# A change to a kernel

A Trainium2 kernel in raw Bass for eight cores. Each change is traced through the code before it is run; then its result is given, and at the end why.

## The inputs

From the reference program:

~~~python
D_MODEL = 2048
BATCH = 2
SEQ = 4096
DEPTH = 1
HEAD_DIM = 128
N_HEADS_DIL = 8
D_DIL = N_HEADS_DIL * HEAD_DIM
DIL_PATTERNS = ((128, 1), (512, 4), (2048, 16))
BLOCK = 128
N_GROUPS_SG = 4
SG_CHUNK = 128
SG_GROUP_DIM = 128
D_SG = N_GROUPS_SG * SG_GROUP_DIM
N_HEADS_MEM = 4
D_MEM_ATTN = N_HEADS_MEM * HEAD_DIM
N_MEM = 256
D_MIX = D_DIL + D_SG + D_MEM_ATTN
D_IN_PROJ = 3 * D_DIL + 2 * D_SG + D_MEM_ATTN
N_BUCKETS = 32
MAX_DISTANCE = 2048
D_FF = -(-(8 * D_MODEL) // (3 * 256)) * 256
DEEPNORM_ALPHA = (2 * DEPTH) ** 0.25
DEEPNORM_BETA = (8 * DEPTH) ** -0.25
LN_EPS = 1e-5
kernel_name = "hybrid_dilated_sgmlp_memxattn_deepnorm_block"
def setup_inputs(seed: int = 0) -> dict:
    key = jax.random.key(seed)
    ks = jax.random.split(key, 20)
    n = jax.random.normal
    f32 = jnp.float32
    return {
        "x": n(ks[0], (BATCH, SEQ, D_MODEL), f32),
        "mem": n(ks[1], (BATCH, N_MEM, D_MODEL), f32),
        "w_in": n(ks[2], (DEPTH, D_MODEL, D_IN_PROJ), f32) * D_MODEL ** -0.5,
        "rel_bias": n(ks[3], (N_BUCKETS, N_HEADS_DIL), f32) * 0.5,
        "sg_ln_g": 1.0 + 0.02 * n(ks[4], (DEPTH, D_SG), f32),
        "sg_ln_b": 0.02 * n(ks[5], (DEPTH, D_SG), f32),
        "w_spatial": n(ks[6], (DEPTH, N_GROUPS_SG, SG_CHUNK, SG_CHUNK), f32) * SG_CHUNK ** -0.5,
        "b_spatial": 1.0 + 0.02 * n(ks[7], (DEPTH, N_GROUPS_SG, SG_CHUNK), f32),
        "w_mem_kv": n(ks[8], (DEPTH, D_MODEL, 2 * D_MEM_ATTN), f32) * D_MODEL ** -0.5,
        "w_out": n(ks[9], (DEPTH, D_MIX, D_MODEL), f32) * (D_MIX ** -0.5 * DEEPNORM_BETA),
        "ln1_g": 1.0 + 0.02 * n(ks[10], (DEPTH, D_MODEL), f32),
        "ln1_b": 0.02 * n(ks[11], (DEPTH, D_MODEL), f32),
        "w_gate": n(ks[12], (DEPTH, D_MODEL, D_FF), f32) * D_MODEL ** -0.5,
        "w_up": n(ks[13], (DEPTH, D_MODEL, D_FF), f32) * D_MODEL ** -0.5,
        "w_down": n(ks[14], (DEPTH, D_FF, D_MODEL), f32) * (D_FF ** -0.5 * DEEPNORM_BETA),
        "ln2_g": 1.0 + 0.02 * n(ks[15], (DEPTH, D_MODEL), f32),
        "ln2_b": 0.02 * n(ks[16], (DEPTH, D_MODEL), f32),
    }
~~~

## The kernel

This version passes the check below. Parts that the changes do not touch are left out, as marked.

~~~python
import contextlib
import math
import numpy as np
import concourse.bass as bass
import concourse.mybir as mybir
from concourse.bass_utils import run_bass_kernel_spmd
F32 = mybir.dt.float32
BF16 = mybir.dt.bfloat16
AF = mybir.ActivationFunctionType
ALU = mybir.AluOpType
K = 1024
NF = 44
ALPHA = float(2.0 ** 0.25)
SCALE = float(128.0 ** -0.5)
LN_EPS = 1e-5
TZROW = 128 * 385 + 128
SBUF_BASE = 16512
GROW = 384
VOWN, VR1H, VR4H, V16A = 0, 1, 2, 3
NVST = 12
KS = [range(0, 1), range(1, 2)] + [range(2 * i, 2 * i + 2) for i in range(1, 7)] + [range(14, 15), range(15, 16)]
KG = [range(4 * i, 4 * i + 4) for i in range(4)]
KA = list(range(8, 16)) + list(range(7))
KB = KA + [7]
MEM_OF = {0: [0, 1], 1: [2], 2: [3], 3: [4], 4: [5], 5: [6], 6: [7], 7: []}
GU_ORDER = [(f, tb) for tb in range(2) for f in range(3)] + [(f, tb) for f in range(3, NF) for tb in range(2)]
DN_ORDER = ([(c, t) for c in range(6) for t in range(8)] + [(6, 0), (6, 1), (7, 0), (7, 1)]
            + [(c, t) for t in range(2, 8) for c in (6, 7)])
OWN_T = list(range(16, 24))
HALO_T = list(range(15, -1, -1))
NORM_AT = {1: 0, 3: 1, 6: 2, 8: 3, 11: 4, 13: 5, 15: 6, 18: 7}
V_ORDER = [(p, t) for p in range(4) for t in OWN_T] + [(p, t) for p in range(4) for t in HALO_T]
V_SEQ = {pt: n for n, pt in enumerate(V_ORDER)}
def head_units(h):
    units = [("r1", i) for i in range(4)] + [("r4", i) for i in range(4)] + [("r16", i) for i in range(4)]
    for j, i in enumerate(MEM_OF[h]):
        units.insert(6 + 4 * j, ("mem", i))
    return units
LAG = 2
SEQ = [(h,) + u for h in range(8) for u in head_units(h)]
def feed_plan(groups, n):
    left, pos, plan = len(groups), 0, []
    end = {g: i for i, g in enumerate(groups)}
    for i in range(2 * n):
        m = -(-left // max(2 * n - 1 - i, 1))
        plan.append((m, sorted((g for g, e in end.items() if pos <= e < pos + m), key=end.get)))
        pos, left = pos + m, left - m
    return [plan[2 * i:2 * i + 2] for i in range(n)]
def unit_buffers():
    st_n = pt_n = 0
    st_of, pt_of, st_prev, pt_prev, st_last, pt_last = {}, {}, {}, {}, {}, {}
    for h in range(8):
        for u in head_units(h):
            key = (h,) + u
            if u[0] != "mem":
                st_of[key] = st_n % 2
                st_prev[key] = st_last.get(st_n % 2)
                st_last[st_n % 2] = key
                st_n += 1
            slots = []
            for _ in range(2 if u[0] == "mem" else 1):
                slots.append(pt_n % 4)
                pt_n += 1
# ... lines 64 to 68 left out
def cols(t, start, step, n):
    return t[:, start:start + step * (n - 1) + 1:step]
def build_program():
    nc = bass.Bass("TRN2", target_bir_lowering=False)
    def din(name, shape):
        return nc.dram_tensor(name, shape, F32, kind="ExternalInput")
# ... lines 75 to 80 left out
    d_winqk = din("winqk", [8, 128, 16 * 256])
    d_winv = din("winv", [4, 128, 16 * 256])
    d_winsg = din("winsg", [4, 128, 16 * 256])
    d_wkv = din("wkv", [4, 128, 16 * 256])
    d_wout = din("wout", [4, 128, 16 * 512])
# ... lines 86 to 99 left out
    d_out = nc.dram_tensor("out", [1024, 2048], F32, kind="ExternalOutput")
    d_g = nc.dram_tensor("gtab", [1, 24 * GROW], F32)
    d_tz = nc.dram_tensor("tz", [1, 24 * TZROW], F32)
    d_vd = nc.dram_tensor("vd", [4, 3072 * 256], BF16)
    d_x1 = nc.dram_tensor("x1d", [1024, 2048], F32)
    d_wdb = nc.dram_tensor("wdb", [128, NF * 256], BF16)
    d_wob = nc.dram_tensor("wob", [4, 128, 16 * 512], BF16)
    def bcast_rows(handle, n):
        return bass.AP(handle, 0, [[0, 128], [1, n]])
    def piece(handle, i):
        return handle.ap()[i].rearrange("p (k c) -> p k c", c=256)
    def A(name, shape, dt, off):
        return nc.alloc_sbuf_tensor_at(name, shape, dt, offset=SBUF_BASE + int(off))
# ... lines 113 to 115 left out
    ocatT = A("ocatT", [128, 16, 1024], BF16, 96 * K)
    ring = [A(f"ring{i}", [128, 16, 256], BF16, (128 + 8 * i) * K) for i in range(4)]
    def headset(b, off):
        return dict(QT=A(f"QT{b}", [128, 1024], BF16, off), Q16=A(f"QS{b}", [128, 16, 64], BF16, off + 2 * K),
                    KN=A(f"KN{b}", [128, 1536], BF16, off + 4 * K), KH=A(f"KH{b}", [128, 16, 128], BF16, off + 7 * K),
                    KO=A(f"KO{b}", [128, 16, 64], BF16, off + 11 * K))
# ... lines 122 to 183 left out
    def sg_of(n):
        return (sge if n < 6 else sgt)[n % 2]
    def hT_ap(f, cs):
        return hTa[:, f, cs] if f < 32 else hTb[:, f - 32, cs]
    def Yc(c):
        return Y0[:, :, :] if c == 0 else Y1[:, c - 1, :, :] if c < 5 else Y5[:, :, :]
    def y_pieces(t):
        return ((Y1[:, :, t, :], 256, 4), (Y5[:, t:t + 1, :], 1280, 1), (Y0[:, t:t + 1, :], 0, 1),
                (Yr[t % 4][:, :].rearrange("p (c d) -> p c d", d=256), 1536, 2))
    def Yt(c, t):
        return Yc(c)[:, t, :] if c < 6 else Yr[t % 4][:, (c - 6) * 256:(c - 5) * 256]
    def xtile(k, t):
        if t < 16:
            return xTh[:, t // 4, k, (t % 4) * 128:(t % 4 + 1) * 128]
        return xTo[:, k, (t - 16) * 128:(t - 15) * 128]
# ... lines 199 to 202 left out
    def slots_of(n):
        h = SEQ[n][0]
        return plans[h][n - sum(len(head_units(x)) for x in range(h))]
    def unit_index(n):
        return n - sum(len(head_units(x)) for x in range(SEQ[n][0]))
    def head_ends(n):
        return n + 1 == len(SEQ) or SEQ[n + 1][0] != SEQ[n][0]
    def qk_names(h):
        own = [("q", h, 0), ("q", h, 1), ("ko", h, 0), ("ko", h, 1)]
        halo = [("kh", h, tb) for tb in ((3, 2, 1, 0) if h < 7 else (3, 0, 1, 2))]
        return halo + own if h == 7 else own + halo
    def by_dve(name):
        if name[0] == "v":
            return V_SEQ[name[1:]] % 2 == 0
        if name[0] == "km":
            return name[1] % 2 == 0
        if name[0] == "vm":
            return name[2] % 2 == 0
        return name[0] in ("ko", "kh") and name[2] in ((0,) if name[0] == "ko" else (3, 1))
    with contextlib.ExitStack() as st:
        psf = [st.enter_context(nc.psum_tensor(f"psf{i}", [128, 512], F32)) for i in range(8)]
        def sem(name):
            return st.enter_context(nc.semaphore(name))
        full = [sem(f"full{b}") for b in range(8)]
        free = [sem(f"free{b}") for b in range(8)]
        p0_in = [sem(f"p0_in{s}") for s in range(10)]
        ring_in = [sem(f"ring_in{i}") for i in range(4)]
        xth_in = [sem(f"xth_in{i}") for i in range(4)]
        c0_in, c1_in, c2_in, ln1g_in, ln1b_in, ln2_in = sem("c0_in"), sem("c1_in"), sem("c2_in"), sem("ln1g_in"), sem("ln1b_in"), sem("ln2_in")
        vg_in = [sem(f"vg_in{s}") for s in range(4)]
        mem_in, kvs_in = sem("mem_in"), [sem("kvs_in0"), sem("kvs_in1")]
        g_out, tz_out = sem("g_out"), sem("tz_out")
        vst_out = [sem(f"vst_out{i}") for i in range(NVST)]
        v1_in, v4_in, v16_in = sem("v1_in"), sem("v4_in"), sem("v16_in")
        t1_in, t4_in, t16_in = sem("t1_in"), sem("t4_in"), sem("t16_in")
        wo_in, wob_out = [sem(f"wo_in{c}") for c in range(4)], sem("wob_out")
        xc0_in, xr_in = sem("xc0_in"), [sem(f"xr_in{i}") for i in range(3)]
        x1_out = [sem(f"x1_out{t}") for t in range(8)]
        wdb_out, wd7_in = sem("wdb_out"), [sem(f"wd7_in{i}") for i in range(4)]
        gu_in, wd_in = [sem(f"gu_in{i}") for i in range(3)], [sem("wd_in0"), sem("wd_in1")]
        y_in, out_done = [sem(f"y_in{c}") for c in range(6)], sem("out_done")
        yr_in, yr_out = [sem(f"yr_in{i}") for i in range(4)], [sem(f"yr_out{i}") for i in range(4)]
        consts = sem("consts")
        sg_var, sg_std, vln_ready, mixed = sem("sg_var"), sem("sg_std"), sem("vln_ready"), sem("mixed")
        t16o_set = sem("t16o_set")
        u_ready, vg_ready = sem("u_ready"), sem("vg_ready")
        p_ready = [sem(f"p_ready{i}") for i in range(4)]
        rdm_ready, rden, normed = sem("rdm_ready"), sem("rden"), sem("normed")
        ln1_var, ln1_std, x1_piece, xb_piece = sem("ln1_var"), sem("ln1_std"), sem("x1_piece"), sem("xb_piece")
        ln2_var, ln2_std, y_piece = sem("ln2_var"), sem("ln2_std"), sem("y_piece")
        dve_step, act_step = sem("dve_step"), sem("act_step")
        PS = {}
        def bank(name):
            return psf[PS[name][0]]
        def wait_full(e, name):
            e.wait_ge(full[PS[name][0]], PS[name][1])
        def wait_free(e, name):
            e.wait_ge(free[PS[name][0]], PS[name][1])
        p_nth, p_n = {}, [0] * 4
        for h in range(8):
            for u in head_units(h):
                if u[0] != "mem":
                    s = pt_of[(h,) + u][0]
                    p_n[s] += 1
                    p_nth[(h,) + u] = p_n[s]
        with nc.Block() as block:
            @block.tensor
            def _(e):
                def begin(name):
                    n = len(PS)
                    PS[name] = (n % 8, n // 8 + 1)
                    if n >= 8:
                        e.wait_ge(free[n % 8], n // 8)
                    return psf[n % 8]
                GT = [(g, tb) for g in range(4) for tb in range(2)]
# ... lines 278 to 282 left out
                        if s % 5 < 4:
                            for k in KS[s]:
                                for g, tb in GT:
                                    e.matmul(bank(("u", half, g, tb))[:, :], lhsT=uw[:, k, g * 128:(g + 1) * 128],
                                             rhs=xTo[:, k, tb * 512:(tb + 1) * 512], start=(k == 8 * half), stop=False)
                        else:
                            for g, tb in GT:
                                for k in KS[s]:
                                    ins = e.matmul(bank(("u", half, g, tb))[:, :], lhsT=uw[:, k, g * 128:(g + 1) * 128],
                                                   rhs=xTo[:, k, tb * 512:(tb + 1) * 512], start=False, stop=(k == 8 * half + 7))
                                ins.then_inc(full[PS["u", half, g, tb][0]], 1)
                def vg_half(half):
                    for s in range(2):
                        e.wait_ge(vg_in[2 * half + s], 32)
                        for t in range(8):
                            ps = begin(("vg", half, t)) if s == 0 else bank(("vg", half, t))
                            for k in KG[2 * half + s]:
                                ins = e.matmul(ps[:, :], lhsT=xTo[:, k, t * 128:(t + 1) * 128], rhs=wsg[:, k, :],
                                               start=(k == 8 * half), stop=(k == 8 * half + 7))
                            if s == 1:
                                ins.then_inc(full[PS["vg", half, t][0]], 1)
                for half in range(2):
                    u_half(half)
                    vg_half(half)
                def group(name, lhs, rhs, width=512, n=16):
                    ps = begin(name)
                    for k in range(n):
                        ins = e.matmul(ps[:, 0:width], lhsT=lhs(k), rhs=rhs(k), start=(k == 0), stop=(k == n - 1))
                    ins.then_inc(full[PS[name][0]], 1)
                def v_group(p, t):
                    group(("v", p, t), lambda k: xtile(k, t), lambda k: ring[p][:, k, :], 256)
                def mix_group(i):
                    g, half = i // 2, i % 2
                    pv = begin(("mix", i))[:, :].rearrange("p (c i) -> p c i", i=128)
                    e.wait_ge(vln_ready, 4 * half + 4)
                    for ch in range(4):
                        ins = e.matmul(pv[:, ch, :], lhsT=vln[:, 4 * half + ch, g * 128:(g + 1) * 128], rhs=wsTm[:, g, :],
                                       start=True, stop=True)
                    ins.then_inc(full[PS["mix", i][0]], 1)
                for p in range(4):
                    e.wait_ge(ring_in[p], 16)
                    if p == 1:
                        e.wait_ge(consts, 3)
                        for r in range(3):
                            ps = begin(("rel", r))
                            e.matmul(ps[:, 0:384], lhsT=relrep[:, :, :].rearrange("p a h -> p (a h)"), rhs=ohs[:, r, :],
                                     start=True, stop=True).then_inc(full[PS["rel", r][0]], 1)
                    if p == 2:
                        e.wait_ge(consts, 4)
                    for j, t in enumerate(OWN_T):
                        v_group(p, t)
                        if p >= 2 and j % 2 == 1:
                            mix_group(2 * (j // 2) + (p - 2))
                def halo_values(p):
                    for t in HALO_T:
                        if p == 0 and t % 4 == 3:
                            e.wait_ge(xth_in[t // 4], 32)
                        v_group(p, t)
                def qm_groups(heads, slot, loads):
                    e.wait_ge(ring_in[slot], 16 * loads)
                    for h in heads:
                        for tb in range(2):
                            group(("qm", h, tb), lambda k: ring[slot][:, k, (h % 2) * 128:(h % 2 + 1) * 128],
                                  lambda k: xTo[:, k, tb * 512:(tb + 1) * 512])
                halo_values(0)
                halo_values(1)
                e.wait_ge(mem_in, 16)
                for h in range(4):
                    if h % 2 == 0:
                        e.wait_ge(kvs_in[h // 2], 16)
                    group(("km", h), lambda k: kvs[h // 2][:, k, (h % 2) * 128:(h % 2 + 1) * 128], lambda k: memTb[:, k, :], 256)
                halo_values(2)
                for pi in range(2):
                    e.wait_ge(kvs_in[pi], 32)
                    for mt in range(2):
                        group(("vm", pi, mt), lambda k: memTb[:, k, mt * 128:(mt + 1) * 128], lambda k: kvs[pi][:, k, :], 256)
                qm_groups((0, 1), 1, 2)
                halo_values(3)
                qm_groups((2, 3), 2, 2)
                def qk_feed(h):
                    e.wait_ge(ring_in[h % 2], 16 * (h // 2 + (2 if h % 2 == 0 else 3)))
                    sl = ring[h % 2]
                    for name in qk_names(h):
                        c0 = 0 if name[0] == "q" else 128
                        ps = begin(name)
                        for k in range(16):
                            rhs = xTh[:, name[2], k, :] if name[0] == "kh" else xTo[:, k, name[2] * 512:(name[2] + 1) * 512]
                            ins = e.matmul(ps[:, :], lhsT=sl[:, k, c0:c0 + 128], rhs=rhs, start=(k == 0), stop=(k == 15))
                            if k == 15:
                                ins.then_inc(full[PS[name][0]], 1)
                            yield
                def wo0_feed():
                    e.wait_ge(wo_in[0], 32)
                    e.wait_ge(mixed, 8)
                    wait_free(e, ("mn", 7))
                    for t, k in WO0:
                        ps = begin(("wo0", t)) if k == KA[0] else bank(("wo0", t))
                        stop = k == (6 if t >= 2 else 5)
                        if t == 2 and k == 6:
                            e.wait_ge(normed, 7)
                        ins = e.matmul(ps[:, :], lhsT=ocatT[:, k, t * 128:(t + 1) * 128], rhs=woc[0][:, k, :],
                                       start=(k == KA[0]), stop=stop)
                        if stop:
                            ins.then_inc(full[PS["wo0", t][0]], 1)
                        yield
                def scores(h, kind, i):
                    H = hs[h % 2]
                    QT, KN, Q16, KH, KO = H["QT"], H["KN"], H["Q16"], H["KH"], H["KO"]
                    if kind == "mem":
                        hm, tb = i // 2, i % 2
                        wait_free(e, ("qm", hm, tb))
                        if i == 0:
                            wait_free(e, ("km", 3))
# ... lines 396 to 503 left out
                def wo_mm(c, t, ps, j):
                    k = KB[j]
                    ins = e.matmul(ps[:, :], lhsT=ocatT[:, k, t * 128:(t + 1) * 128], rhs=woc[c][:, k, :],
                                   start=(j == 0), stop=(j == 15))
                    if j == 15:
                        ins.then_inc(full[PS["wo", t, c][0]], 1)
                def transposes(t):
                    e.wait_ge(xb_piece, 3 * t + 3)
                    for half in range(2):
                        pb = begin(("tr", t, half))[:, :].bitcast(BF16)
                        for kk in range(8):
                            k = half * 8 + kk
                            ins = e.transpose(out=pb[:, kk * 128:(kk + 1) * 128], in_=xb[t % 2][:, k * 128:(k + 1) * 128],
                                              identity=identb[:, :])
                        ins.then_inc(full[PS["tr", t, half][0]], 1)
                def wo_c0(t):
                    ps = begin(("wo0b", t))
                    if t < 2:
                        e.matmul(ps[:, :], lhsT=ocatT[:, 6, t * 128:(t + 1) * 128], rhs=woc[0][:, 6, :], start=True, stop=False)
                    e.matmul(ps[:, :], lhsT=ocatT[:, 7, t * 128:(t + 1) * 128], rhs=woc[0][:, 7, :],
                             start=(t >= 2), stop=True).then_inc(full[PS["wo0b", t][0]], 1)
# ... lines 525 to 549 left out
                for n, (f, tb) in enumerate(GU_ORDER):
# ... lines 551 to 555 left out
                    w = gu[f % 3]
                    group(("gate", f, tb), lambda k: w[:, k, 0:128], lambda k: x1T[:, k, tb * 512:(tb + 1) * 512])
                    if n == 1:
                        transposes(6)
                    group(("up", f, tb), lambda k: w[:, k, 128:256], lambda k: x1T[:, k, tb * 512:(tb + 1) * 512])
                    if n == 2:
                        transposes(7)
# ... lines 563 to 575 left out
            def _(e):
                steps = 0
                GT = [(g, tb) for g in range(4) for tb in range(2)]
                def u_ap(g, tb):
                    return uT[:, g, tb * 512:(tb + 1) * 512]
                for g, tb in GT:
                    name = ("u", 0, g, tb)
                    wait_full(e, name)
                    e.copy(out=u_ap(g, tb), in_=bank(name)[:, :]).then_inc(free[PS[name][0]], 1)
                for t in range(8):
                    name = ("vg", 0, t)
                    wait_full(e, name)
                    e.copy(out=vg[:, t, :], in_=bank(name)[:, :]).then_inc(free[PS[name][0]], 1)
                for g, tb in GT:
                    wait_free(e, ("u", 1, g, tb))
                    e.activation(out=u_ap(g, tb), in_=u_ap(g, tb), func=AF.Gelu_apprx_tanh).then_inc(u_ready, 1)
                for t in range(8):
                    wait_free(e, ("vg", 1, t))
                    e.activation(out=vg[:, t, :], in_=vg[:, t, :], func=AF.Gelu_apprx_tanh).then_inc(vg_ready, 1)
                def v_evac(p, t):
                    n = V_SEQ[p, t]
                    if n % 2 == 0:
                        return
                    name = ("v", p, t)
                    wait_full(e, name)
                    if n >= NVST:
                        e.wait_ge(vst_out[n % NVST], 16 * (n // NVST))
                    e.copy(out=vst[n % NVST][:, :], in_=bank(name)[:, 0:256]).then_inc(free[PS[name][0]], 1)
                for p in range(4):
                    for j, t in enumerate(OWN_T):
                        v_evac(p, t)
                        if 8 * p + j in NORM_AT:
                            c = NORM_AT[8 * p + j]
                            e.wait_ge(sg_var, c + 1)
                            e.sqrt(out=mv_b[:, c, 2:3], in_=mv_b[:, c, 2:3]).then_inc(sg_std, 1)
                def repeat_table(r, n):
                    e.dma_start(out=bass.AP(d_tz, r * TZROW, [[TZROW, n], [385, 128], [1, 384]]),
                                in_=bass.AP(d_g, r * GROW, [[GROW, n], [0, 128], [1, 384]])).then_inc(tz_out, 16)
                def qm_evacs(heads):
                    for h in heads:
                        for tb in range(2):
                            name = ("qm", h, tb)
                            wait_full(e, name)
                            e.mul(out=ocatT[:, 12 + h, tb * 512:(tb + 1) * 512], in_=bank(name)[:, :],
                                  mul=SCALE).then_inc(free[PS[name][0]], 1)
                for p in range(2):
                    for t in HALO_T:
                        v_evac(p, t)
                e.wait_ge(g_out, 16)
                repeat_table(0, 6)
                for h in (1, 3):
                    name = ("km", h)
                    wait_full(e, name)
                    e.copy(out=KmT[:, h, :], in_=bank(name)[:, 0:256]).then_inc(free[PS[name][0]], 1)
                for t in HALO_T:
                    v_evac(2, t)
                for pi in range(2):
                    name = ("vm", pi, 1)
                    wait_full(e, name)
                    e.copy(out=Vm[:, 1, pi * 256:(pi + 1) * 256], in_=bank(name)[:, 0:256]).then_inc(free[PS[name][0]], 1)
                qm_evacs((0, 1))
                for t in HALO_T:
                    v_evac(3, t)
                qm_evacs((2, 3))
                def qk_evac(name):
                    kind, h, tb = name
                    if kind != "q" and by_dve(name):
                        return
                    H = hs[h % 2]
                    ps = bank(name)
                    wait_full(e, name)
                    by_16 = ps[:, :].rearrange("p (i c) -> p c i", c=16)
                    if kind == "q":
                        e.mul(out=H["QT"][:, tb * 512:(tb + 1) * 512], in_=ps[:, :], mul=SCALE)
                        ins = e.mul(out=H["Q16"][:, :, 32 * tb:32 * tb + 32], in_=by_16, mul=SCALE)
                    elif kind == "ko":
                        e.copy(out=H["KN"][:, 512 + tb * 512:1024 + tb * 512], in_=ps[:, :])
                        ins = e.copy(out=H["KO"][:, :, 32 * tb:32 * tb + 32], in_=by_16)
                    else:
                        ins = e.copy(out=H["KH"][:, :, 32 * tb:32 * tb + 32], in_=by_16)
                    ins.then_inc(free[PS[name][0]], 1)
                def free_probabilities(key):
                    for was in pt_prev[key]:
                        if was is not None:
                            wait_full(e, ("mn", was[2]) if was[1] == "mem" else ("pv",) + was)
                def exps(h, kind, i):
                    key = (h, kind, i)
                    free_probabilities(key)
                    if kind == "mem":
                        for m in range(2):
                            name = ("ms", i, m)
                            wait_full(e, name)
                            e.activation(out=pTt[pt_of[key][m]][:, :], in_=bank(name)[:, :],
                                         func=AF.Exp).then_inc(free[PS[name][0]], 1)
                        return
                    s = pt_of[key][0]
                    if key == (0, "r1", 0):
                        for b in range(NVST):
                            e.wait_ge(vst_out[b], 16 * 8)
                    wait_free(e, ("S",) + key)
                    e.activation(out=pTt[s][:, :], in_=stt[st_of[key]][:, :], func=AF.Exp).then_inc(p_ready[s], 1)
                def weighted_evac(h, kind, i):
                    if kind == "mem":
                        wait_full(e, ("md", i))
                        if i >= 1:
                            wait_free(e, ("mn", i - 1))
                        e.activation(out=rdm[:, :], in_=bank(("md", i))[:, :], func=AF.Ln).then_inc(free[PS["md", i][0]], 1)
                        wait_free(e, ("md", i))
                        e.activation(out=rdm[:, :], in_=rdm[:, :], func=AF.Exp, scale=-1.0).then_inc(rdm_ready, 1)
                    elif kind == "r1" and i % 2 == 1:
                        name = ("pv", h, kind, i)
                        wait_full(e, name)
                        if h >= 1:
                            e.wait_ge(normed, h)
                        e.copy(out=acc[:, :, 256 * i:256 * i + 256],
                               in_=bank(name)[:, :].rearrange("p (a q) -> p a q", a=2)).then_inc(free[PS[name][0]], 1)
                def finish(n, steps):
                    h = SEQ[n][0]
                    weighted_evac(*SEQ[n])
                    if head_ends(n):
                        wait_free(e, ("pv", h, "r16", 3))
                        e.activation(out=acc[:, 1, :], in_=acc[:, 1, :], func=AF.Ln).then_inc(act_step, 1)
                        steps += 1
                        e.wait_ge(act_step, steps)
                        e.activation(out=acc[:, 1, :], in_=acc[:, 1, :], func=AF.Exp, scale=-1.0).then_inc(rden, 1)
                    return steps
                for name in qk_names(0):
                    qk_evac(name)
                for n, u in enumerate(SEQ):
                    exps(*u)
                    if n == 2:
                        repeat_table(6, 18)
                    for s in range(2):
                        if u[0] < 7:
                            for g in slots_of(n)[s][1]:
                                qk_evac(qk_names(u[0] + 1)[g])
                        if s == 0 and n >= LAG:
                            steps = finish(n - LAG, steps)
                for n in range(len(SEQ) - LAG, len(SEQ)):
                    steps = finish(n, steps)
                def ln1_copies(t):
                    if t >= 2:
                        wait_full(e, ("tr", t - 2, 1))
                    for i, (cs, src) in enumerate(((slice(0, 512), xc0[:, t, :]), (slice(512, 1280), xr[t % 3][:, 0:768]),
                                                   (slice(1280, 2048), xr[t % 3][:, 768:1536]))):
                        e.wait_ge(x1_piece, 3 * t + i + 1)
                        e.copy(out=xb[t % 2][:, cs], in_=src).then_inc(xb_piece, 1)
                def transposed(t):
                    for half in range(2):
                        name = ("tr", t, half)
                        wait_full(e, name)
                        e.copy(out=x1T[:, half * 8:half * 8 + 8, t * 128:(t + 1) * 128],
                               in_=bank(name)[:, :].bitcast(BF16).rearrange("p (k d) -> p k d", d=128)).then_inc(free[PS[name][0]], 1)
                for t in range(8):
                    if t >= 1:
                        ln1_copies(t - 1)
                    e.wait_ge(ln1_var, t + 1)
                    e.sqrt(out=mv_c[:, t, 2:3], in_=mv_c[:, t, 2:3]).then_inc(ln1_std, 1)
                    if t >= 2:
                        transposed(t - 2)
                for n, (f, tb) in enumerate(GU_ORDER):
                    name = ("gate", f, tb)
# ... lines 738 to 752 left out
            def _(e):
# ... lines 754 to 769 left out
                def v_evac(p, t):
                    n = V_SEQ[p, t]
                    if n % 2 == 1:
                        return
                    name = ("v", p, t)
                    wait_full(e, name)
                    if n >= NVST:
                        e.wait_ge(vst_out[n % NVST], 16 * (n // NVST))
                    e.tensor_copy(out=vst[n % NVST][:, :], in_=bank(name)[:, 0:256]).then_inc(free[PS[name][0]], 1)
# ... lines 779 to 849 left out
                def qk_evac(name):
                    kind, h, tb = name
                    if kind == "q" or not by_dve(name):
                        return
                    H = hs[h % 2]
                    ps = bank(name)
                    wait_full(e, name)
                    by_16 = ps[:, :].rearrange("p (i c) -> p c i", c=16)
                    if kind == "ko":
                        e.tensor_copy(out=H["KN"][:, 512 + tb * 512:1024 + tb * 512], in_=ps[:, :])
                        ins = e.tensor_copy(out=H["KO"][:, :, 32 * tb:32 * tb + 32], in_=by_16)
                    else:
                        if tb == 3:
                            e.tensor_copy(out=H["KN"][:, 0:512], in_=ps[:, :])
                        ins = e.tensor_copy(out=H["KH"][:, :, 32 * tb:32 * tb + 32], in_=by_16)
                    ins.then_inc(free[PS[name][0]], 1)
                def add_bias(h, kind, i):
# ... lines 867 to 892 left out
                    else:
                        T = T1 if kind == "r1" else T4
# ... lines 895 to 931 left out
                def head_norm(h):
                    e.wait_ge(rden, h + 1)
                    e.tensor_tensor(out=ocatT[:, h, :], in0=acc[:, 0, :], in1=acc[:, 1, :], op=ALU.mult).then_inc(normed, 1)
                def wo0_evac(t):
                    name = ("wo0", t)
                    wait_full(e, name)
                    if t == 0:
                        e.wait_ge(xc0_in, 16)
                    e.scalar_tensor_tensor(out=xc0[:, t, :], in0=xc0[:, t, :], scalar=ALPHA, in1=bank(name)[:, :],
                                           op0=ALU.mult, op1=ALU.add).then_inc(free[PS[name][0]], 1)
# ... lines 942 to 959 left out
                def wo0b_evac(t):
                    name = ("wo0b", t)
                    wait_full(e, name)
                    wait_free(e, ("wo0", t))
                    e.tensor_tensor(out=xc0[:, t, :], in0=bank(name)[:, :], in1=xc0[:, t, :],
                                    op=ALU.add).then_inc(free[PS[name][0]], 1)
                    wait_free(e, name)
                    e.bn_stats(out=stats_c[:, t, 0, :], in_=xc0[:, t, :])
                def wo_evac(t, c):
                    name = ("wo", t, c)
                    wait_full(e, name)
                    if c == 1:
                        e.wait_ge(xr_in[t % 3], 16 * (t // 3 + 1))
                    ap = xr[t % 3][:, (c - 1) * 512:c * 512]
                    e.scalar_tensor_tensor(out=ap, in0=ap, scalar=ALPHA, in1=bank(name)[:, :], op0=ALU.mult,
                                           op1=ALU.add).then_inc(free[PS[name][0]], 1)
                    wait_free(e, name)
                    return e.bn_stats(out=stats_c[:, t, c, :], in_=ap)
# ... lines 978 to 1044 left out
                                           op1=ALU.add).then_inc(free[PS[name][0]], 1)
                    wait_free(e, name)
                    ins = e.bn_stats(out=stats_d[:, t, c, :], in_=ap)
                    if c == 7:
                        ins.then_inc(dve_step, 1)
                        steps += 1
                        e.wait_ge(dve_step, steps)
                        e.bn_aggr(out=mv_d[:, t, 0:2], in_=stats_d[:, t, :, :].rearrange("p c s -> p (c s)")).then_inc(dve_step, 1)
                        steps += 1
                        e.wait_ge(dve_step, steps)
                        e.tensor_scalar_add(out=mv_d[:, t, 2:3], in0=mv_d[:, t, 1:2], scalar1=LN_EPS).then_inc(ln2_var, 1)
                        steps = ln2_norm(t, steps)
            @block.gpsimd
            def _(e):
                def cast(out, in_):
                    return e.dma_start(out=out, in_=in_, max_dma_last_dim=4096)
                xTo_v = d_xTo.ap().rearrange("p (k t) -> p k t", t=1024)
                winu_v = d_winu.ap().rearrange("p (k c) -> p k c", c=512)
                for half in range(2):
                    for s in range(5 * half, 5 * half + 5):
                        ks = slice(KS[s][0], KS[s][-1] + 1)
                        cast(uw[:, ks, :], winu_v[:, ks, :]).then_inc(p0_in[s], 16)
                        cast(xTo[:, ks, :], xTo_v[:, ks, :]).then_inc(p0_in[s], 16)
                    for s in range(2 * half, 2 * half + 2):
                        ks = slice(KG[s][0], KG[s][-1] + 1)
                        for pi in range(2):
                            cast(wsg[:, ks, pi * 256:(pi + 1) * 256], piece(d_winsg, pi)[:, ks, :]).then_inc(vg_in[s], 16)
                wait_full(e, ("u", 0, 3, 1))
                cast(ring[0][:, :, :], piece(d_winv, 0)).then_inc(ring_in[0], 16)
                wait_full(e, ("vg", 0, 7))
                cast(ring[2][:, :, :], piece(d_winv, 2)).then_inc(ring_in[2], 16)
                wait_full(e, ("u", 1, 3, 1))
                cast(ring[1][:, :, :], piece(d_winv, 1)).then_inc(ring_in[1], 16)
                def load_xTh(tb):
                    v = d_xTh.ap()[tb].rearrange("p (k t) -> p k t", t=512)
                    for i in range(2):
                        cast(xTh[:, tb, 8 * i:8 * i + 8, :], v[:, 8 * i:8 * i + 8, :]).then_inc(xth_in[tb], 16)
                load_xTh(3)
                wait_full(e, ("vg", 1, 7))
                cast(ring[3][:, :, :], piece(d_winv, 3)).then_inc(ring_in[3], 16)
                for tb in (2, 1):
                    load_xTh(tb)
                wait_free(e, ("rel", 2))
                e.wait_ge(g_out, 16)
                load_xTh(0)
                e.wait_ge(vln_ready, 8)
                wait_full(e, ("mix", 7))
                cast(memTb[:, :, :], d_memT.ap().rearrange("p (k m) -> p k m", m=256)).then_inc(mem_in, 16)
                cast(kvs[0][:, :, :], piece(d_wkv, 0)).then_inc(kvs_in[0], 16)
                cast(kvs[1][:, :, :], piece(d_wkv, 1)).then_inc(kvs_in[1], 16)
                wait_full(e, ("v", 0, 0))
                cast(ring[0][:, :, :], piece(d_winqk, 0)).then_inc(ring_in[0], 16)
                wait_full(e, ("v", 1, 0))
                cast(ring[1][:, :, :], piece(d_winsg, 2)).then_inc(ring_in[1], 16)
                wait_full(e, ("km", 3))
                cast(kvs[0][:, :, :], piece(d_wkv, 2)).then_inc(kvs_in[0], 16)
                cast(kvs[1][:, :, :], piece(d_wkv, 3)).then_inc(kvs_in[1], 16)
                wait_full(e, ("v", 2, 0))
                cast(ring[2][:, :, :], piece(d_winsg, 3)).then_inc(ring_in[2], 16)
                wait_full(e, ("qm", 1, 1))
                cast(ring[1][:, :, :], piece(d_winqk, 1)).then_inc(ring_in[1], 16)
                for h in range(6):
                    wait_full(e, qk_names(h)[-1])
                    cast(ring[h % 2][:, :, :], piece(d_winqk, h + 2)).then_inc(ring_in[h % 2], 16)
                    if 1 <= h < 5:
                        e.wait_ge(v16_in, 48 * (h + 1))
                        cast(d_wob.ap()[h - 1], d_wout.ap()[h - 1]).then_inc(wob_out, 16)
                for c in range(4):
                    wait_full(e, ("kh", 7, c) if c < 3 else qk_names(7)[-1])
                    if c == 0:
                        e.wait_ge(wob_out, 64)
                    v = d_wob.ap()[c].rearrange("p (k c) -> p k c", c=512)
                    for i in range(2):
                        e.dma_start(out=woc[c][:, 8 * i:8 * i + 8, :], in_=v[:, 8 * i:8 * i + 8, :]).then_inc(wo_in[c], 16)
                def load_gu(f):
                    cast(gu[f % 3][:, :, :], piece(d_wgu, f)).then_inc(gu_in[f % 3], 16)
                e.wait_ge(normed, 8)
                load_gu(0)
                load_gu(1)
                e.wait_ge(x1_out[5], 16 * 2)
                e.wait_ge(xb_piece, 18)
                load_gu(2)
                def load_wd(c):
                    v = d_wd.ap()[c].rearrange("p (k c) -> p k c", c=256)
                    for i in range(4):
                        cast(wdb[c % 2][:, 11 * i:11 * i + 11, :], v[:, 11 * i:11 * i + 11, :]).then_inc(wd_in[c % 2], 16)
                for f in range(NF - 3):
                    wait_full(e, ("up", f, 1))
                    load_gu(f + 3)
                    if f in (8, 16):
# ... lines 1135 to 1139 left out
                for c in range(2, 8):
# ... lines 1141 to 1143 left out
                    if c == 4:
                        cast(d_wdb.ap(), d_wd.ap()[7]).then_inc(wdb_out, 16)
                e.wait_ge(wdb_out, 16)
                for i in range(4):
# ... lines 1148 to 1150 left out
            def _(e):
# ... lines 1152 to 1161 left out
                wait_free(e, ("rel", 2))
                e.dma_start(out=bass.AP(d_g, 0, [[3 * GROW, 8], [GROW, 3], [1, GROW]]), in_=gsb[0:8, :, :]).then_inc(g_out, 16)
                for n, (p, t) in enumerate(V_ORDER):
                    wait_free(e, ("v", p, t))
                    e.dma_start(out=bass.AP(d_vd, (p * 3072 + 128 * t) * 256, [[256, 128], [1, 256]]),
                                in_=vst[n % NVST][:, :]).then_inc(vst_out[n % NVST], 16)
                def vsrc(h, tok, dims):
                    return bass.AP(d_vd, ((h // 2) * 3072 + tok) * 256 + (h % 2) * 128, dims)
                def load_V1(h):
                    e.dma_start(out=T1[:, :], in_=bass.AP(d_tz, (3 * h) * TZROW + 127, [[384, 128], [1, 256]])).then_inc(t1_in, 16)
                    e.dma_start(out=Vt[:, 0:9, :], in_=vsrc(h, 1920, [[256, 128], [128 * 256, 9], [1, 128]])).then_inc(v1_in, 16)
                def load_V4(h):
                    e.dma_start(out=T4[:, :], in_=bass.AP(d_tz, (3 * h + 1) * TZROW + 127, [[384, 128], [1, 256]])).then_inc(t4_in, 16)
                    for m in range(3):
                        e.dma_start(out=Vt[:, 9 + 4 * m:13 + 4 * m, :],
                                    in_=vsrc(h, 1536 + 512 * m, [[4 * 256, 128], [256, 4], [1, 128]])).then_inc(v4_in, 16)
                def load_V16(h):
                    off = (3 * h + 2) * TZROW + 127
                    e.dma_start(out=T16h[:, :], in_=bass.AP(d_tz, off + 128, [[384, 128], [1, 64]])).then_inc(t16_in, 16)
                    e.dma_start(out=T16o[0:64, 0:64], in_=bass.AP(d_tz, off, [[384, 64], [1, 64]])).then_inc(t16_in, 16)
                    e.dma_start(out=T16o[64:128, 64:128], in_=bass.AP(d_tz, off, [[384, 64], [1, 64]])).then_inc(t16_in, 16)
                    e.dma_start(out=Vt[:, 21:37, :], in_=vsrc(h, 0, [[16 * 256, 128], [256, 16], [1, 128]])).then_inc(v16_in, 16)
                    for ci in range(2):
                        e.dma_start(out=Vt[64 * ci:64 * ci + 64, 37:45, :],
                                    in_=vsrc(h, 2048 + ci, [[16 * 256, 64], [2 * 256, 8], [1, 128]])).then_inc(v16_in, 16)
                for b in range(NVST):
                    e.wait_ge(vst_out[b], 16 * 8)
                e.wait_ge(tz_out, 16)
                e.wait_ge(mixed, 8)
                wait_full(e, ("vm", 1, 1))
                load_V1(0)
                load_V4(0)
                e.wait_ge(t16o_set, 1)
                load_V16(0)
                for h in range(7):
                    if h == 6:
                        wait_full(e, ("kh", 7, 3))
                        e.dma_start(out=xc0[:, :, :],
                                    in_=d_xo.ap().rearrange("(t p) c -> p t c", p=128)[:, :, 0:512]).then_inc(xc0_in, 16)
                    wait_full(e, ("pv", h, "r1", 3))
                    if h == 1:
                        e.wait_ge(tz_out, 32)
                    load_V1(h + 1)
                    wait_full(e, ("pv", h, "r4", 3))
                    load_V4(h + 1)
                    wait_full(e, ("pv", h, "r16", 3))
                    load_V16(h + 1)
                def load_xr(t):
                    e.dma_start(out=xr[t % 3][:, :], in_=d_xo.ap()[t * 128:(t + 1) * 128, 512:2048]).then_inc(xr_in[t % 3], 16)
                wait_full(e, ("S", 6, "r16", 3))
                load_xr(0)
                load_xr(1)
                e.wait_ge(normed, 8)
                e.dma_start(out=ln1g[:, :], in_=bcast_rows(d_ln1g, 2048)).then_inc(ln1g_in, 16)
                e.dma_start(out=ln1b[:, :], in_=bcast_rows(d_ln1b, 2048)).then_inc(ln1b_in, 16)
                load_xr(2)
                for t in range(8):
                    e.wait_ge(x1_piece, 3 * t + 3)
                    e.dma_start(out=d_x1.ap()[t * 128:(t + 1) * 128, 0:512], in_=xc0[:, t, :]).then_inc(x1_out[t], 16)
                    e.dma_start(out=d_x1.ap()[t * 128:(t + 1) * 128, 512:2048], in_=xr[t % 3][:, :]).then_inc(x1_out[t], 16)
                    if t + 3 < 8:
                        e.wait_ge(xb_piece, 3 * t + 3)
                        e.wait_ge(x1_out[t], 32)
                        load_xr(t + 3)
                x1_v = d_x1.ap().rearrange("(t p) c -> p t c", p=128)
                for t in range(8):
                    e.wait_ge(x1_out[t], 32)
                wait_full(e, ("wo", 7, 3))
                e.dma_start(out=Y0[:, :, :], in_=x1_v[:, :, 0:256]).then_inc(y_in[0], 16)
                wait_full(e, ("up", NF - 1, 1))
                for c in range(1, 6):
                    e.dma_start(out=Yc(c), in_=x1_v[:, :, c * 256:(c + 1) * 256]).then_inc(y_in[c], 16)
                wait_free(e, ("up", NF - 1, 1))
                def load_Yr(t):
                    e.dma_start(out=Yr[t % 4][:, :], in_=d_x1.ap()[t * 128:(t + 1) * 128, 1536:2048]).then_inc(yr_in[t % 4], 16)
# ... lines 1237 to 1255 left out
def _tile_k(w):
    kd, c = w.shape
    return np.ascontiguousarray(w.reshape(kd // 128, 128, c).transpose(1, 0, 2)).reshape(128, (kd // 128) * c)
def _t5_bucket(dist):
    d = np.maximum(dist, 1).astype(np.float32)
    large = 16 + (np.log(d / np.float32(16)) / np.float32(math.log(2048 / 16)) * np.float32(16)).astype(np.int32)
    large = np.minimum(large, 31)
    return np.where(dist < 16, dist, large)
_NC_CACHE = {}
# ... lines 1265 to 1334 left out
~~~

## The check

Each version is built for the chip and then run in the instruction-level simulator with its race detector on. The run must end, and the outputs must be finite and agree with the reference within bounds. A version can fail by a data race, a semaphore race, a deadlock, NaN or inf, wrong values, a read of memory that it has not written, or a refusal by the build. The simulator fills memory that was never written with NaN and refuses most reads of bytes that still belong to an earlier tile.

## Change 1, to the kernel above

~~~diff
--- before.py
+++ after.py
@@ -30,6 +30,7 @@
 HALO_T = list(range(15, -1, -1))
 NORM_AT = {1: 0, 3: 1, 6: 2, 8: 3, 11: 4, 13: 5, 15: 6, 18: 7}
 V_ORDER = [(p, t) for p in range(4) for t in OWN_T] + [(p, t) for p in range(4) for t in HALO_T]
+VRING = [0, 2, 1, 3]
 V_SEQ = {pt: n for n, pt in enumerate(V_ORDER)}
 def head_units(h):
     units = [("r1", i) for i in range(4)] + [("r4", i) for i in range(4)] + [("r16", i) for i in range(4)]
@@ -310,7 +311,7 @@
                         ins = e.matmul(ps[:, 0:width], lhsT=lhs(k), rhs=rhs(k), start=(k == 0), stop=(k == n - 1))
                     ins.then_inc(full[PS[name][0]], 1)
                 def v_group(p, t):
-                    group(("v", p, t), lambda k: xtile(k, t), lambda k: ring[p][:, k, :], 256)
+                    group(("v", p, t), lambda k: xtile(k, t), lambda k: ring[VRING[p]][:, k, :], 256)
                 def mix_group(i):
                     g, half = i // 2, i % 2
                     pv = begin(("mix", i))[:, :].rearrange("p (c i) -> p c i", i=128)
@@ -320,7 +321,7 @@
                                        start=True, stop=True)
                     ins.then_inc(full[PS["mix", i][0]], 1)
                 for p in range(4):
-                    e.wait_ge(ring_in[p], 16)
+                    e.wait_ge(ring_in[VRING[p]], 16)
                     if p == 1:
                         e.wait_ge(consts, 3)
                         for r in range(3):
@@ -356,9 +357,9 @@
                     e.wait_ge(kvs_in[pi], 32)
                     for mt in range(2):
                         group(("vm", pi, mt), lambda k: memTb[:, k, mt * 128:(mt + 1) * 128], lambda k: kvs[pi][:, k, :], 256)
-                qm_groups((0, 1), 1, 2)
+                qm_groups((0, 1), 2, 2)
                 halo_values(3)
-                qm_groups((2, 3), 2, 2)
+                qm_groups((2, 3), 1, 2)
                 def qk_feed(h):
                     e.wait_ge(ring_in[h % 2], 16 * (h // 2 + (2 if h % 2 == 0 else 3)))
                     sl = ring[h % 2]
@@ -621,8 +622,9 @@
                 for p in range(2):
                     for t in HALO_T:
                         v_evac(p, t)
-                e.wait_ge(g_out, 16)
-                repeat_table(0, 6)
+                        if (p, t) == (1, 9):
+                            e.wait_ge(g_out, 16)
+                            repeat_table(0, 6)
                 for h in (1, 3):
                     name = ("km", h)
                     wait_full(e, name)
@@ -634,6 +636,7 @@
                     wait_full(e, name)
                     e.copy(out=Vm[:, 1, pi * 256:(pi + 1) * 256], in_=bank(name)[:, 0:256]).then_inc(free[PS[name][0]], 1)
                 qm_evacs((0, 1))
+                repeat_table(6, 18)
                 for t in HALO_T:
                     v_evac(3, t)
                 qm_evacs((2, 3))
@@ -703,8 +706,6 @@
                     qk_evac(name)
                 for n, u in enumerate(SEQ):
                     exps(*u)
-                    if n == 2:
-                        repeat_table(6, 18)
                     for s in range(2):
                         if u[0] < 7:
                             for g in slots_of(n)[s][1]:
@@ -1072,9 +1073,9 @@
                 wait_full(e, ("u", 0, 3, 1))
                 cast(ring[0][:, :, :], piece(d_winv, 0)).then_inc(ring_in[0], 16)
                 wait_full(e, ("vg", 0, 7))
-                cast(ring[2][:, :, :], piece(d_winv, 2)).then_inc(ring_in[2], 16)
+                cast(ring[2][:, :, :], piece(d_winv, 1)).then_inc(ring_in[2], 16)
                 wait_full(e, ("u", 1, 3, 1))
-                cast(ring[1][:, :, :], piece(d_winv, 1)).then_inc(ring_in[1], 16)
+                cast(ring[1][:, :, :], piece(d_winv, 2)).then_inc(ring_in[1], 16)
                 def load_xTh(tb):
                     v = d_xTh.ap()[tb].rearrange("p (k t) -> p k t", t=512)
                     for i in range(2):
@@ -1095,13 +1096,13 @@
                 wait_full(e, ("v", 0, 0))
                 cast(ring[0][:, :, :], piece(d_winqk, 0)).then_inc(ring_in[0], 16)
                 wait_full(e, ("v", 1, 0))
-                cast(ring[1][:, :, :], piece(d_winsg, 2)).then_inc(ring_in[1], 16)
+                cast(ring[2][:, :, :], piece(d_winsg, 2)).then_inc(ring_in[2], 16)
                 wait_full(e, ("km", 3))
                 cast(kvs[0][:, :, :], piece(d_wkv, 2)).then_inc(kvs_in[0], 16)
                 cast(kvs[1][:, :, :], piece(d_wkv, 3)).then_inc(kvs_in[1], 16)
                 wait_full(e, ("v", 2, 0))
-                cast(ring[2][:, :, :], piece(d_winsg, 3)).then_inc(ring_in[2], 16)
-                wait_full(e, ("qm", 1, 1))
+                cast(ring[1][:, :, :], piece(d_winsg, 3)).then_inc(ring_in[1], 16)
+                wait_full(e, ("qm", 3, 1))
                 cast(ring[1][:, :, :], piece(d_winqk, 1)).then_inc(ring_in[1], 16)
                 for h in range(6):
                     wait_full(e, qk_names(h)[-1])
~~~

### Trace

1. The hunks, in order.
   - Hunk 1 adds the host list `VRING = [0, 2, 1, 3]`.
   - Hunks 2 and 3 make `v_group` read `ring[VRING[p]]` and make the per-`p` wait use `ring_in[VRING[p]]`.
   - Hunk 4 swaps the slots of the two `qm_groups` calls: heads 0,1 read `ring[2]` and heads 2,3 read `ring[1]`, each with `loads` 2.
   - Hunk 5 moves `g_out` and `repeat_table(0, 6)` on the scalar queue inside the halo loop, at (p,t) = (1,9). It touches `d_g`, `d_tz` and `tz_out`.
   - Hunk 6 adds `repeat_table(6, 18)` after `qm_evacs((0, 1))`. Hunk 7 removes it from the unit loop at `n == 2`.
   - Hunk 8 loads `winv` 1 into `ring[2]` and `winv` 2 into `ring[1]`.
   - Hunk 9 loads `winsg` 2 into `ring[2]` and `winsg` 3 into `ring[1]`, and makes the `winqk` 1 load wait for `("qm", 3, 1)`.

2. Does each value pass read its own weights? The gpsimd casts now put `winv` pieces 0, 1, 2, 3 in rings 0, 2, 1, 3. `VRING` maps p = 0, 1, 2, 3 to rings 0, 2, 1, 3. The piece index equals p in every case. The waits are `ring_in[0]`, `[2]`, `[1]`, `[3]`, each at 16 and each covering one cast. The halo passes use the same `v_group` after those waits. Contents and names agree.

3. Are the second loads safe against earlier reads? `winsg` 2 enters `ring[2]` after `wait_full(e, ("v", 1, 0))`. `HALO_T` ends at 0, so ("v",1,0) is the last group that reads `ring[VRING[1]] = ring[2]`. `winsg` 3 enters `ring[1]` after ("v",2,0), the last reader through `VRING[2] = 1`. The `full` increment hangs on the last matmul of a group, and the Trainium skill's TensorE page states that matmuls complete in program order. So both overwrites are ordered.

4. Are the counts met? `ring_in[2]` goes 16 (winv 1), then 32 (winsg 2), and `qm_groups((0, 1), 2, 2)` waits for 32. `ring_in[1]` goes 16 (winv 2), 32 (winsg 3), 48 (winqk 1). `qm_groups((2, 3), 1, 2)` waits for 32, and `qk_feed(1)` waits for 16 * (0 + 3) = 48. The cast of `winqk` 1 comes after ("qm",3,1), so its increment cannot help meet the wait for 32. `qk_feed(0)` waits for 32 on `ring_in[0]`, filled by `winv` 0 and `winqk` 0. Every ring wait has one possible set of increments.

5. Does the later wait for `("qm", 3, 1)` close a cycle? That group needs `winsg` 3, cast just before the wait, and bank releases from the scalar engine's evacuations. `winqk` 1 is first needed by `qk_feed(1)`, after the qm groups on the tensor queue. The tensor engine does not need anything behind this gpsimd wait to reach ("qm",3,1). No cycle appears, and the name is already in `PS` because the tensor block is traced first.

6. Can the scalar engine stall at (1,9)? V_SEQ[1,9] = 32 + 16 + 6 = 54, which is even, so `v_evac` returns and the engine goes on to `e.wait_ge(g_out, 16)`. The SP queue issues `g_out` after `wait_free(e, ("rel", 2))` and before its first `vst` store. The rel groups run in the own-token part at p == 1, long before the halo. In addition, `load_xTh(0)` already needs `g_out`, and halo tiles t < 4 of p = 0 need that load. The wait is therefore met with no help from the scalar engine past this point.

7. Are the two table copies legal and disjoint? The first writes rows 0 to 5 of `d_tz`, the second rows 6 to 23. Within a row the furthest offset is 127 * 385 + 383 = 49278, and `TZROW` is 49408, so rows do not overlap. Both read `d_g`, complete after the `g_out` wait that precedes both. The data they move is right.

8. What orders the two increments of `tz_out`? Each copy ends in `.then_inc(tz_out, 16)`. The first wait is on SP: `e.wait_ge(tz_out, 16)` before `load_V1(0)`. The second, `e.wait_ge(tz_out, 32)`, comes at h == 1.
   In the old code the second copy followed `exps` of unit 2. That had passed `wait_free(e, ("S", 0, "r1", 0))`, and that unit's bias uses `T1`, which `load_V1(0)` fills after SP's wait for 16. (The body of `add_bias` is partly left out, so that link is the evident one rather than a printed one.) The old place thus put the second increment behind the first wait.

9. Is there such an order now? Between the two copies the scalar engine evacuates the later halo tiles of p = 1, km 1 and 3, halo p = 2, vm and qm 0,1. Their waits are `full` and `vst_out` semaphores. None waits for `tz_out`, and none rests on a load by SP behind its `tz_out` wait.

   From the other side, SP reaches that wait only after `e.wait_ge(vst_out[b], 16 * 8)` for all 12 slots. 96 stores over 12 slots means every tile, n = 95 (p = 3, t = 0) included. The scalar engine evacuates n = 95 after it has issued `repeat_table(6, 18)`. So on every schedule the second copy is issued before SP's wait for 16.

10. Does sharing the scalar queue make 16 mean the first copy? The Trainium skill's DMA page says completion is not FIFO per issuing engine, and that two DMAs in flight on one semaphore can pass an intermediate wait before the earlier has landed. Its rule for k makes it concrete. The first copy's destination has outer dim 6, so k = 6 and 10 is posted at once. The second has outer dim 18, so k = 9 and 7 is posted at once. 10 + 7 = 17 already passes 16 with no data landed. Hence the wait for 16 can be met by different increments.

11. What rides on that wait? `load_V1(0)`, `load_V4(0)` and `load_V16(0)` read rows 0, 1 and 2 of `d_tz`, which belong to the first copy. No other printed wait orders them after it. `consts`, `mixed`, `vm` and `t16o_set` concern other buffers. The long time between issue and use makes stale bytes improbable in a simulated run, but it orders nothing. The same gap also leaves the read of `d_tz` without an order, as a consequence of the semaphore.

12. Weighing. The ring renaming is consistent in contents, counts and reuse, and the moved `g_out` wait cannot block. The fault left is `tz_out`: two unordered increments of 16 against a wait for 16, present on every schedule. The unordered DRAM read follows from it, so it ranks second. Values would probably come out right by timing, so the detector is the likely reporter. The forecast is a semaphore race on `tz_out`.

Verdict before the run: it fails with a semaphore race (chance of passing: 9 in 100).

### Result

The version failed with a semaphore race.

~~~text
SemaphoreRace: SP (I-15511) waits for semaphore $148 tz_out >= 16, which can be met by Activation (I-12026) (incremented it to 16) and also by Activation (I-12082) (incremented it to 32): on hardware the wait may pass after either.
~~~

## Trying a fix

Steps 8 to 10 found this: `repeat_table(0, 6)` is I-12026, the moved `repeat_table(6, 18)` is I-12082, and SP's I-15511 is the wait for 16. The second increment must follow the first copy's completion; a scalar wait there supplies that and keeps the early issue.

~~~diff
--- before.py
+++ after.py
@@ -637,4 +637,5 @@
                     e.copy(out=Vm[:, 1, pi * 256:(pi + 1) * 256], in_=bank(name)[:, 0:256]).then_inc(free[PS[name][0]], 1)
                 qm_evacs((0, 1))
+                e.wait_ge(tz_out, 16)
                 repeat_table(6, 18)
                 for t in HALO_T:
~~~

Only the first copy can now bring `tz_out` to 16, and the second is issued after that, so SP's wait for 16 also orders the reads of rows 0 to 5. The wait for 32 needs both. The new wait cannot close a cycle, since the first copy needs only `g_out`, already passed. The ring counts, 32 and 48, stay ordered by reads. A hidden fault in left-out lines about buffer overlap is the remaining risk. Chance of passing: 91 in 100.

The patched version passed the check.

The pass confirms that `e.wait_ge(tz_out, 16)` on the scalar queue cures the race; the patched version was not run on a chip. It keeps every part of the change, but gives up the overlap of the two table copies and also holds later scalar work behind the first. The cause's "must follow" is too strict: even on the shared `tz_out`, a second increment ordered after SP's wait for 16 would be safe too, but at the new place that wait comes later than the copy. A second semaphore would need neither order. No other place needs mending.

## Why change 1 failed

The deciding rule is in the message and on the Trainium skill's DMA page: issue order on one queue is not completion order, and two DMAs in flight on one semaphore can fill each other's count. By that page a chip could pass the wait early and read unwritten rows of `d_tz`. Not run. Before the change, `exps` of unit 0 stood between the copies; its scores likely need `T1`, loaded after SP's wait (`add_bias` is partly left out).

The trace in hindsight. Right, and by the true cause. Step 9 decided it: the 96 stores force the second copy to be issued before SP's wait, while nothing holds it behind the first copy's completion. Step 10 supplied the rule and the arithmetic.

Recounted and holding: V_SEQ[1,9] = 54, 49278 below 49408, `ring_in[1]` at 16, 32, 48.

Step 8 rests on the left-out `add_bias` and says so. The unordered `d_tz` read of step 11 is gone in the patched version: a count of 16 now means the first copy, and rows from 6 on wait for 32. That version's pass also agrees with steps 2 to 6 on the ring slots and the moved `g_out` wait.

To carry over. When a DMA is moved and shares a completion semaphore with an earlier one, and some wait takes the first one's count alone, check whether it is still issued only after the wait for the first one's count, or only after the first one's completion; if neither holds, one cure is to wait for that count on the issuing queue before the second DMA, another to give the two separate semaphores.
